# A change to a kernel

A Trainium2 kernel in Tile. Each change is traced through the code before it is run; then its result is given, and at the end why.

## The inputs

From the reference program:

~~~python
D_MODEL = 2048
BATCH = 1
SEQ = 256
DEPTH = 1
GRID_W = 64
MEM_LEN = 256
ATT_HEAD_DIM = 128
ATT_WIDTH = D_MODEL // 2
ATT_HEADS = ATT_WIDTH // ATT_HEAD_DIM
ATT_KV_HEADS = 2
Q_BLOCK = 128
ROPE_THETA = 10000.0
ML_WIDTH = D_MODEL - ATT_WIDTH
ML_HEADS = 4
ML_V_DIM = ML_WIDTH // ML_HEADS
ML_QK_DIM = ML_V_DIM // 2
ML_CHUNK = 64
MIX_WIDTH = ATT_WIDTH + ML_WIDTH
IN_SPLITS = (ATT_WIDTH, ATT_KV_HEADS * ATT_HEAD_DIM, ATT_KV_HEADS * ATT_HEAD_DIM,
             ML_HEADS * ML_QK_DIM, ML_HEADS * ML_QK_DIM, ML_WIDTH, ML_WIDTH,
             2 * ML_HEADS, 2 * ML_HEADS)
IN_TOTAL = sum(IN_SPLITS)
XA_HEADS = 4
XA_HEAD_DIM = D_MODEL // XA_HEADS
PEER_HEADS = 8
PEER_NKEYS = 128
PEER_EXPERTS = PEER_NKEYS * PEER_NKEYS
PEER_TOPK = 16
PEER_QDIM = 256
PEER_BLOCK = 128
ALPHA = (2.0 * DEPTH) ** 0.25
BETA = (8.0 * DEPTH) ** -0.25
LN_EPS = 1e-5
RMS_EPS = 1e-6
kernel_name = "hybrid_attn_mlstm_peer_encoder"
_first_inputs = setup_inputs
~~~

The reference program's inputs, by name, type and shape:

~~~text
x: float32 [1, 256, 2048]
mem: float32 [1, 256, 2048]
w_in: float32 [1, 2048, 4624]
b_igate: float32 [1, 2, 4]
b_fgate: float32 [1, 2, 4]
att_q_norm: float32 [1, 128]
att_k_norm: float32 [1, 128]
ml_norm: float32 [1, 1024]
w_out: float32 [1, 2048, 2048]
ln1_g: float32 [1, 2048]
ln1_b: float32 [1, 2048]
xa_wq: float32 [1, 2048, 2048]
xa_wk: float32 [1, 2048, 2048]
xa_wv: float32 [1, 2048, 2048]
xa_wo: float32 [1, 2048, 2048]
ln2_g: float32 [1, 2048]
ln2_b: float32 [1, 2048]
peer_wq: float32 [1, 2048, 2048]
peer_subkeys: float32 [1, 8, 2, 128, 128]
peer_u: float32 [1, 16384, 2048]
peer_v: float32 [1, 16384, 2048]
ln3_g: float32 [1, 2048]
ln3_b: float32 [1, 2048]
~~~

## The kernel

This version passes the check below. Parts that the changes do not touch are left out, as marked.

~~~python
import math
from collections import deque
from contextlib import ExitStack
import concourse.bass as bass
import concourse.tile as tile
from concourse import mybir
from concourse.masks import make_identity
F32 = mybir.dt.float32
F32R = mybir.dt.float32r
U32 = mybir.dt.uint32
I32 = mybir.dt.int32
BF16 = mybir.dt.bfloat16
AF = mybir.ActivationFunctionType
ALU = mybir.AluOpType
AX = mybir.AxisListType
P = 128
T = 256
NT = 2
D = 2048
KT = D // P
ALPHA = 2.0 ** 0.25
LN_EPS = 1e-5
RMS_EPS = 1e-6
NEG = -1.0e30
HEADS = 8
NQ = 32
LEAD = 11
VPACE = 3.6
LAG = 3
VFROM = 14
ROW = 258
FAR = 65536.0
CAPS = (52, 31, 31)
BASE = (0, CAPS[0], CAPS[0] + CAPS[1])
PLACES = sum(CAPS) * P
STAGES = ((16, (4, 2, 2)), (40, (13, 7, 7)), (72, (25, 14, 14)), (96, (34, 19, 19)), (112, (40, 23, 23)), (128, CAPS))
def body(tc, x, xT, memT, w_inA, w_inB, b_igate, b_fgate, att_q_norm, att_k_norm, ml_norm, w_out,
         ln1_g, ln1_b, xa_wq, xa_wk, xa_wv, xa_wo, ln2_g, ln2_b, lncol,
         peer_wq, subkeysT, peer_uT, peer_v, ln3_g, ln3_b, cos_t, sin_t, out,
         dbg=None, nq=NQ):
    nc = tc.nc
    V, S, G, PE = nc.vector, nc.scalar, nc.gpsimd, nc.tensor
    dbg = dbg or {}
    def dump(name, ap):
        if name in dbg:
            nc.sync.dma_start(dbg[name], ap)
    ctx = ExitStack()
    def pool(name, bufs=1, space=None, stack=ctx):
        kw = {"space": space} if space is not None else {}
        return stack.enter_context(tc.tile_pool(name=name, bufs=bufs, **kw))
    PS = bass.MemoryType.PSUM
    cp = pool("const")
    opB_p = pool("opB")
    acc_p = pool("acc")
    raw_p = pool("raw", 5)
    hi_p = pool("hi", 3)
    lo_p = pool("lo", 3)
    ps_tp = pool("ps_tp", 2, PS)
    ps_ms = pool("ps_ms", 2, PS)
    ps_pj = pool("ps_pj", 4, PS)
    dram = pool("dram", 1, bass.MemoryType.DRAM)
    def tp_tile(name):
        return ps_tp.tile([P, 512], F32, name=name, tag="tp")
    def ms_tile(name):
        return ps_ms.tile([P, 512], F32, name=name, tag="ms")
    def pj_tile(name):
        return ps_pj.tile([P, 512], F32, name=name, tag="pj")
    def raw_tile(name):
        return raw_p.tile([P, 2048], F32, name=name, tag="raw")
    S.preload_act_table_set("natural_log_exp_and_others")
    ident = cp.tile([P, P], F32, name="ident")
    make_identity(nc, ident)
    iota = cp.tile([P, P], F32, name="iota")
    G.iota(iota, [[1, P]], channel_multiplier=0, allow_small_or_imprecise_dtypes=True)
    eps_c = cp.tile([P, 2], F32, name="eps_c")
    G.memset(eps_c[:, 0:1], RMS_EPS)
    G.memset(eps_c[:, 1:2], LN_EPS)
    def copy_on(eng, dst, src):
        if eng == 0:
            S.copy(dst, src)
        else:
            V.tensor_copy(dst, src)
    def split(hi, lo, src):
        S.copy(hi, src)
        V.tensor_tensor(lo, src, hi.bitcast(F32), ALU.subtract)
    def rsqrt(dst, src, scale, eps_ap, tmp_pool, n, nm):
        v = tmp_pool.tile([P, n], F32, name=f"rsv_{nm}", tag=f"rsv{n}")
        t = tmp_pool.tile([P, n], F32, name=f"rst_{nm}", tag=f"rst{n}")
        V.tensor_scalar(v, src, scale, eps_ap, ALU.mult, ALU.add)
        S.activation(t, v, AF.Ln)
        S.activation(dst, t, AF.Exp, scale=-0.5)
        V.tensor_tensor(t, dst, dst, ALU.mult)
        V.tensor_tensor(t, t, v, ALU.mult)
        V.tensor_scalar(t, t, -0.5, 1.5, ALU.mult, ALU.add)
        V.tensor_tensor(dst, dst, t, ALU.mult)
    def new_op(p, nm):
        return (p.tile([P, KT, T], F32R, name=nm + "_h", tag="oph"),
                p.tile([P, KT, T], F32R, name=nm + "_l", tag="opl"))
    def op_chunk(op, src, kg, nm, parts=1):
        xs = raw_tile(f"{nm}s{kg}")[:, :1024].rearrange("p (k t) -> p k t", k=4)
        n = 4 // parts
        for i in range(parts):
            k = slice(i * n, i * n + n)
            nc.sync.dma_start(xs[:, k, :], src[kg][:, k, :])
            ko = slice(kg * 4 + i * n, kg * 4 + i * n + n)
            split(op[0][:, ko, :], op[1][:, ko, :], xs[:, k, :])
    def proj_gen(op, w, width, nm, consumer, ps_tile=None, before=None):
        ps = [(ps_tile or pj_tile)(f"{nm}_ps{t}") for t in range(NT)]
        for kg in range(4):
            if before is not None:
                before(kg)
            raw = raw_tile(f"{nm}_r{kg}").rearrange("p (k c) -> p k c", k=4)[:, :, :width]
            if before is not None and kg == 0:
                for k2 in range(4):
                    nc.scalar.dma_start(raw[:, k2, :], w[kg][:, k2, :])
            else:
                nc.sync.dma_start(raw, w[kg])
            for k2 in range(2):
                hi = hi_p.tile([P, 1024], F32R, name=f"{nm}_h{kg}{k2}", tag="hi")
                lo = lo_p.tile([P, 1024], F32R, name=f"{nm}_l{kg}{k2}", tag="lo")
                hv = hi.rearrange("p (k c) -> p k c", k=2)[:, :, :width]
                lv = lo.rearrange("p (k c) -> p k c", k=2)[:, :, :width]
                if before is not None and kg == 0:
                    for kk in range(2):
                        split(hv[:, kk, :], lv[:, kk, :], raw[:, 2 * k2 + kk, :])
                else:
                    split(hv, lv, raw[:, 2 * k2:2 * k2 + 2, :])
                for kk in range(2):
                    k = kg * 4 + k2 * 2 + kk
                    st, sp = k == 0, k == KT - 1
                    for t in range(NT):
                        s = slice(t * P, (t + 1) * P)
                        PE.matmul(ps[t][:, :width], op[0][:, k, s], hv[:, kk, :], start=st, stop=False)
                        PE.matmul(ps[t][:, :width], op[1][:, k, s], hv[:, kk, :], start=False, stop=False)
                    for t in range(NT):
                        s = slice(t * P, (t + 1) * P)
                        PE.matmul(ps[t][:, :width], op[0][:, k, s], lv[:, kk, :], start=False, stop=sp)
            if kg == 3:
                late.append(lambda: consumer(ps))
            yield
    late = deque()
    side = deque()
    def flush():
        while late:
            late.popleft()()
    def step(n, q=side, fl=True):
        if fl:
            flush()
        while n > 0 and q:
            if next(q[0], "end") == "end":
                q.popleft()
            else:
                n -= 1
    def proj(*a, n=0, **k):
        g = proj_gen(*a, **k)
        for i, _ in enumerate(g):
            step(n, fl=i < 3)
    def proj_pair(a, b, lead):
        ga, gb = proj_gen(*a), proj_gen(*b)
        for g, n in ((ga, lead), (gb, lead), (ga, 4 - lead), (gb, 4 - lead)):
            for _ in range(n):
                next(g)
                flush()
    st1 = ExitStack()
    opA_p = pool("opA", 1, None, st1)
    st2 = ExitStack()
    ap_ = pool("attn", 1, None, st2)
    ap2 = pool("attn2", 2, None, st2)
    lnc = opA_p.tile([P, 4, KT], F32, name="lnc")
    xop = new_op(opA_p, "xT")
    bgate = ap_.tile([P, 16], F32, name="bgate")
    tabc = ap_.tile([P, 2, NT, P], F32, name="tabc")
    tabs = ap_.tile([P, 2, NT, P], F32, name="tabs")
    mixop = new_op(opB_p, "mixT")
    hA = acc_p.tile([P, NT, D], F32, name="hA", tag="acc")
    hm = hA[:, :, 0:1024]
    mk = ap_.tile([P, NT, 512], F32, name="mk")
    mva = ap_.tile([P, NT, 4, 257], F32, name="mva")
    so = ap_.tile([P, NT, 1024], F32, name="so")
    gt = ap_.tile([P, NT, 16], F32, name="gt")
    G.memset(mva[:, :, :, 256:257], 1.0)
    def to_hA(c0):
        def f(ps):
            for t in range(NT):
                copy_on(t, hA[:, t, c0:c0 + 512], ps[t])
        return f
    def softmax_rows(sp, p, nblk, scale, nm):
        mx = ap2x.tile([P, nblk], F32, name=f"mx{nm}", tag=f"mx{nblk}")
        ls = ap2x.tile([P, nblk], F32, name=f"ls{nm}", tag=f"ls{nblk}")
        V.tensor_reduce(mx, sp, AX.X, ALU.max)
        V.tensor_scalar(mx, mx, -scale, None, ALU.mult)
        for j in range(nblk):
            S.activation(p[:, j, :], sp[:, j, :], AF.Exp, bias=mx[:, j:j + 1], scale=scale,
                         accum_out=ls[:, j:j + 1])
        V.reciprocal(ls, ls)
        for j in range(nblk):
            V.tensor_scalar(p[:, j, :], p[:, j, :], ls[:, j:j + 1], None, ALU.mult)
    ap2x = ap2
    def rope(parts, heads, nm):
        nh_ = len(heads)
        ss = ap_.tile([P, NT, nh_], F32, name=f"ss{nm}")
        for tt in range(NT):
            for i, h in enumerate(heads):
                scr = ap2.tile([P, 256], F32, name=f"sq{nm}{tt}{h}", tag="sq")
                S.activation(scr[:, :P], hA[:, tt, h * P:(h + 1) * P], AF.Square,
                             accum_out=ss[:, tt, i:i + 1])
            yield
        rs = ap_.tile([P, NT, nh_], F32, name=f"rs{nm}")
        rsqrt(rs.rearrange("p a b -> p (a b)"), ss.rearrange("p a b -> p (a b)"),
              1.0 / P, eps_c[:, 0:1], ap_, NT * nh_, nm)
        for tt in range(NT):
            i0 = 0
            for h0, nh, w_ in parts:
                qv = hA[:, tt, h0 * P:(h0 + nh) * P].rearrange("p (h f) -> p h f", h=nh)
                V.tensor_tensor(qv, qv, rs[:, tt, i0:i0 + nh].unsqueeze(2).to_broadcast([P, nh, P]), ALU.mult)
                t1 = ap2.tile([P, 4, P], F32, name=f"rt1_{tt}{h0}", tag="rt1", bufs=1)[:, :nh]
                t2 = ap2.tile([P, 4, P], F32, name=f"rt2_{tt}{h0}", tag="rt2")[:, :nh]
                q6 = qv.rearrange("p h (g a f) -> p h g a f", g=2, a=2)
                t6 = t2.rearrange("p h (g a f) -> p h g a f", g=2, a=2)
                s6 = tabs[:, w_, tt].rearrange("p (g a f) -> p g a f", g=2, a=2)
                for g_ in range(2):
                    for hf in range(2):
                        V.tensor_tensor(t6[:, :, g_, hf, :], q6[:, :, g_, 1 - hf, :],
                                        s6[:, g_, hf, :].unsqueeze(1).to_broadcast([P, nh, 32]), ALU.mult)
                V.tensor_tensor(t1, qv, tabc[:, w_, tt].unsqueeze(1).to_broadcast([P, nh, P]), ALU.mult)
                V.tensor_tensor(qv, t1, t2, ALU.add)
                i0 += nh
                yield
    kT = ap_.tile([P, 2, T], F32, name="kT")
    def gqa(hps):
        def heads_T(dst, h0, nm):
            tp = tp_tile(nm)
            for j in range(2):
                for tt in range(NT):
                    PE.transpose(tp[:, j * T + tt * P:j * T + (tt + 1) * P],
                                 hA[:, tt, (h0 + j) * P:(h0 + j + 1) * P], ident)
            V.tensor_copy(dst.rearrange("p a b -> p (a b)"), tp)
# ... lines 238 to 241 left out
        for hp in hps:
            kv = hp // 2
            qT = ap2.tile([P, 2, T], F32, name=f"qT{hp}", tag="qT")
# ... lines 245 to 247 left out
            for tt in range(NT):
# ... lines 249 to 252 left out
                p = ap2.tile([P, 2, T], F32, name=f"gp{hp}{tt}", tag=f"gp{tt}", bufs=1)
# ... lines 254 to 257 left out
            for j in range(2):
# ... lines 259 to 263 left out
                pT = ap2.tile([P, 2, T], F32, name=f"gpT{hp}{j}", tag="pT")
# ... lines 265 to 272 left out
    def mgates():
        V.tensor_tensor(gt, gt, bgate.unsqueeze(1).to_broadcast([P, NT, 16]), ALU.add)
        az = ap_.tile([P, NT, 8], F32, name="az")
# ... lines 276 to 287 left out
        nM = ap_.tile([4, 2, T], F32, name="nM")
# ... lines 289 to 291 left out
        def dr(a, d):
            return a[:, d, :] if d == 0 else a[:, d, ::-1]
# ... lines 294 to 304 left out
        col = ap_.tile([P, 2, 2, NT, 4], F32, name="gcol")
# ... lines 306 to 312 left out
        sel = ap_.tile([4, 4, P], F32, name="sel")
        V.tensor_copy(sel, ident[:4, :4].unsqueeze(2).to_broadcast([4, 4, P]))
        msk = ap_.tile([P, 2, P], F32, name="msk")
# ... lines 316 to 320 left out
        ml.update(nM=nM, col=col, sel=sel, msk=msk)
        mss = ap_.tile([P, NT, 4], F32, name="mss")
        ml.update(hm=hm, mss=mss)
        yield
    def mlstm(h):
        nM, col, sel, msk, hm, mss = (ml[k] for k in ("nM", "col", "sel", "msk", "hm", "mss"))
        qkT = ap2.tile([P, 2, T], F32, name=f"mqkT{h}", tag="mqkT")
# ... lines 328 to 336 left out
        sS = ap2.tile([P, 2, T], F32, name=f"msS{h}", tag="msS", bufs=1)
        S.activation(sS.rearrange("p a b -> p (a b)"), sT, AF.Copy, scale=P ** -0.5)
        yield
        W = []
        for d in range(2):
            bc = tp_tile(f"mbc{h}{d}")
            PE.matmul(bc[:, :T], sel[:, h, :], nM[:, d, :], start=True, stop=True)
            dd = ap2.tile([P, 3, P], F32, name=f"mD{h}{d}", tag="mD")
# ... lines 345 to 355 left out
        for tt in range(NT):
            ps = []
            for d in range(2):
# ... lines 359 to 363 left out
                r = ap2.tile([P, 1], F32, name=f"mr{h}{tt}{d}", tag=f"mr{d}")
# ... lines 365 to 372 left out
            scr = ap2.tile([P, 256], F32, name=f"msq{h}{tt}", tag="sq")
            S.activation(scr, hv, AF.Square, accum_out=mss[:, tt, h:h + 1])
            yield
    def mlstm_out():
        hm, mss = ml["hm"], ml["mss"]
        rs = ap_.tile([P, NT, 4], F32, name="mrs")
# ... lines 379 to 394 left out
    def log_sigmoid(dst, src, tmp):
        S.activation(tmp, src, AF.Abs)
        S.activation(tmp, tmp, AF.Exp, scale=-1.0)
        S.activation(tmp, tmp, AF.Ln, bias=1.0)
        V.scalar_tensor_tensor(dst, src, 0.0, tmp, ALU.min, ALU.subtract)
    def sig(tt, c, src):
        log_sigmoid(so[:, tt, c], src, so[:, tt, c])
        S.activation(so[:, tt, c], so[:, tt, c], AF.Exp)
        V.tensor_tensor(so[:, tt, c], so[:, tt, c], mlrow[:, c], ALU.mult)
    def c_mk(ps):
        for t in range(NT):
            copy_on(t, mk[:, t, :], ps[t])
    def c_mv(h0):
        def f(ps):
            for t in range(NT):
                copy_on(t, mva[:, t, h0:h0 + 2, 0:256], ps[t].rearrange("p (a b) -> p a b", a=2))
        return f
    def c_g(ps):
        for t in range(NT):
            V.tensor_copy(gt[:, t, :], ps[t][:, 248:264])
        side.append(mgates())
        for t in range(NT):
            sig(t, slice(776, 1024), ps[t][:, 0:248])
    def c_mo(c0, w):
        def f(ps):
            for t in range(NT):
                sig(t, slice(c0, c0 + w), ps[t][:, :w])
        return f
# ... lines 423 to 442 left out
    def xchunk(kg):
        op_chunk(xop, xT, kg, "x", 4 if kg == 0 else 1)
        if kg == 3:
            small_loads()
# ... lines 447 to 469 left out
    res = acc_p.tile([P, NT, D], F32, name="res1", tag="acc")
    for tt in range(NT):
        nc.sync.dma_start(res[:, tt, :], x[0, tt * P:(tt + 1) * P, :])
    def add_res(bn, blk):
        def f(ps):
            c = slice(blk * 512, (blk + 1) * 512)
            for t in range(NT):
                V.scalar_tensor_tensor(res[:, t, c], res[:, t, c], ALPHA, ps[t], ALU.mult, ALU.add)
                V.bn_stats(bn[:, t, blk, :], res[:, t, c])
        return f
    def ln_stats(bn, nm, pl):
        mv = pl.tile([P, NT, 2], F32, name=f"mv{nm}", tag="lnmv")
        rs = pl.tile([P, NT], F32, name=f"lrs{nm}", tag="lnrs")
        nb = pl.tile([P, NT], F32, name=f"lnb{nm}", tag="lnnb")
        for t in range(NT):
            V.bn_aggr(mv[:, t, :], bn[:, t])
        rsqrt(rs, mv[:, :, 1], 1.0, eps_c[:, 1:2], pl, NT, f"ln{nm}")
        V.scalar_tensor_tensor(nb, mv[:, :, 0], -1.0, rs, ALU.mult, ALU.mult)
        return rs, nb, mv
    def ln_to_op(op, bn, li_, nm, pl, pl2):
        rs, nb, mv = ln_stats(bn, nm, pl)
        for blk in range(4):
# ... lines 492 to 494 left out
            for kp in range(2):
                tp = tp_tile(f"{nm}tp{blk}{kp}")
                tm = pl2.tile([P, 2, T], F32, name=f"{nm}tm{blk}{kp}", tag="lntm")
# ... lines 498 to 509 left out
    def ln_res(g_row, b_row, nm):
        gr = raw_tile(f"{nm}g")
        br = raw_tile(f"{nm}b")
        nc.sync.dma_start(gr, g_row.to_broadcast([P, D]))
        nc.sync.dma_start(br, b_row.to_broadcast([P, D]))
        for t in range(NT):
            for blk in range(4):
                c = slice(blk * 512, (blk + 1) * 512)
                V.tensor_tensor(res[:, t, c], res[:, t, c], gr[:, c], ALU.mult)
                V.tensor_tensor(res[:, t, c], res[:, t, c], br[:, c], ALU.add)
                yield
    bn1 = cr_.tile([P, NT, 4, 6], F32, name="bn1")
# ... lines 522 to 531 left out
    ckT = cr_.tile([P, KT, T], F32, name="ckT")
    cv = cr_.tile([P, NT, D], F32, name="cv")
    def block_T(dst, ps, nm):
        kb = cr2.tile([P, NT, 512], F32, name=f"kb{nm}", tag="kb")
        for t in range(NT):
            copy_on(t, kb[:, t, :], ps[t])
        for kp in range(2):
            tp = tp_tile(f"{nm}btp{kp}")
            for j in range(2):
                for tt in range(NT):
                    PE.transpose(tp[:, j * T + tt * P:j * T + (tt + 1) * P],
                                 kb[:, tt, (kp * 2 + j) * P:(kp * 2 + j + 1) * P], ident)
            copy_on(kp, dst[:, kp * 2:kp * 2 + 2, :], tp.rearrange("p (a b) -> p a b", a=2))
# ... lines 545 to 547 left out
    def c_v(blk):
        def f(ps):
            for t in range(NT):
                copy_on(t, cv[:, t, blk * 512:(blk + 1) * 512], ps[t])
        return f
# ... lines 553 to 558 left out
    def cross_head(h):
        def f(ps):
            qT = cr2.tile([P, 4, T], F32, name=f"cqT{h}", tag="cqT")
# ... lines 562 to 567 left out
            p = cr2.tile([P, 2, T], F32, name=f"cp{h}", tag="cp")
# ... lines 569 to 574 left out
            pT = cr2.tile([P, 2, T], F32, name=f"cpT{h}", tag="cpT")
# ... lines 576 to 586 left out
    table = dram.tile([PLACES, ROW], F32, name="table")
    res_d = dram.tile([P, NT, D], F32, name="res_d")
    zr = cr_.tile([P, ROW], F32, name="zr")
    G.memset(zr, 0.0)
    for h in range(4):
        proj(x1op, xa_wq[h], 512, f"wq{h}", cross_head(h))
        if h < 3:
            lo, hi = STAGES[-2][1][h], CAPS[h]
            r0 = (BASE[h] + lo) * P
            nc.sync.dma_start(table[r0:r0 + (hi - lo) * P, :].rearrange("(p r) w -> p r w", p=P),
                              zr.unsqueeze(1).to_broadcast([P, hi - lo, ROW]))
    flush()
    bn2 = cr_.tile([P, NT, 4, 6], F32, name="bn2")
# ... lines 600 to 612 left out
    ghp = [stG.enter_context(tc.tile_pool(name="gh", bufs=LEAD - 4, side="right"))]
    ghp0 = stG0.enter_context(tc.tile_pool(name="gh0", bufs=4, side="right"))
    sm_ = pool("small", 1, None, stU)
    gd = dram.tile([P, 16, 16, P], F32, name="gate_dram")
# ... lines 617 to 623 left out
    slT = ta.tile([P, 3, T], F32, name="slT")
    tvs = [ta.tile([P, 16, 16], F32, name=f"tv{t}") for t in range(NT)]
    tis = [ta.tile([P, 16, 16], U32, name=f"ti{t}") for t in range(NT)]
    def top16(vals, idx, src, scratch):
        V.max(vals[:, 0:8], src)
        V.max_index(idx[:, 0:8], vals[:, 0:8], src)
        V.match_replace(scratch, vals[:, 0:8], src, -3.0e38)
        V.max(vals[:, 8:16], scratch)
        V.max_index(idx[:, 8:16], vals[:, 8:16], scratch)
    def topk1(blk, tt, sS):
        for j in range(4):
            scr = ta2.tile([P, P], F32, name=f"scr{blk}{tt}{j}", tag="scr")
            top16(tvs[tt][:, blk * 4 + j, :], tis[tt][:, blk * 4 + j, :], sS[:, j, :], scr)
            if j % 2:
                yield
    def c_pq(blk):
        def f(ps):
# ... lines 641 to 652 left out
            for tt in range(NT):
# ... lines 654 to 657 left out
                sS = ta2.tile([P, 4, P], F32, name=f"psS{blk}{tt}", tag="psS")
# ... lines 659 to 664 left out
    def Ugen(q, early=True):
        def done(h):
            g = (ghp0 if q < 4 else ghp[0]).tile([P, NT, 512], F32, name=f"gh{q}", tag="gh")
            for t in range(NT):
                S.activation(g[:, t, :], h[t], AF.Gelu)
            ghs[q] = g
            if q == nq - 1:
                tc.keep_in_program_order(S.preload_act_table_set("natural_log_exp_and_others"))
        return proj_gen(x2op, peer_uT[q], 512, f"u{q}", done, ps_tile=pj_tile if early else ms_tile)
    def topk2(tt):
        iF, jF, bS = (ta2.tile([P, HEADS, 16], F32, name=f"{n}{tt}", tag=n) for n in ("iF", "jF", "bS"))
        tf = ta2.tile([P, 16, 16], F32, name=f"tf{tt}", tag="tf", bufs=1)
# ... lines 677 to 679 left out
        for hp in range(4):
            pos = ta2.tile([P, 2, 16], U32, name=f"pos{tt}{hp}", tag="pos")
            for j in range(2):
                h = hp * 2 + j
                cand = ta2.tile([P, 16, 16], F32, name=f"cand{tt}{h}", tag="cand")
                V.tensor_tensor(cand, tvv[:, h, 0, :].unsqueeze(2).to_broadcast([P, 16, 16]),
                                tvv[:, h, 1, :].unsqueeze(1).to_broadcast([P, 16, 16]), ALU.add)
                scr = ta2.tile([P, 256], F32, name=f"scc{tt}{h}", tag="scc")
                top16(bS[:, h, :], pos[:, j, :], cand.rearrange("p a b -> p (a b)"), scr)
                yield
            ab = ta2.tile([P, 2, 2, 16], U32, name=f"ab{tt}{hp}", tag="ab")
            V.tensor_scalar(ab[:, 0], pos, 4, None, ALU.logical_shift_right)
            V.tensor_scalar(ab[:, 1], pos, 15, None, ALU.bitwise_and)
            abf = ta2.tile([P, 2, 2, 16], F32, name=f"abf{tt}{hp}", tag="abf")
            V.tensor_copy(abf, ab)
            for c, dst in ((0, iF), (1, jF)):
                eq = ta2.tile([P, 32, 16], F32, name=f"eq{tt}{hp}{c}", tag="eq", bufs=1)
# ... lines 697 to 702 left out
        mxs = ta2.tile([P, HEADS], F32, name=f"mxs{tt}", tag="mxs")
# ... lines 704 to 714 left out
    def gates(tt):
        pend = deque()
        def finish():
            tch, t4, stg, ohs = pend.popleft()
            gp = (tp_tile if t4 % 2 else ms_tile)(f"gp{tch}_{t4}")
            for t1, (ohj, ohi) in enumerate(ohs):
                PE.matmul(gp[:, t1 * P:(t1 + 1) * P], ohj, ohi, start=True, stop=True)
            S.copy(stg[:, :, t4 * 4:(t4 + 1) * 4].rearrange("p i t -> p t i"),
                   gp.rearrange("p (t i) -> p t i", t=4))
            if t4 == 3:
                nc.scalar.dma_start(gd[:, :, tch, :], stg.rearrange("p (g i) t -> p g (i t)", g=16))
        for tch in range(tt * 8, tt * 8 + 8):
            stg = stgp.tile([P, P, 16], F32, name=f"stg{tch}", tag="stg")
            for t4 in range(4):
                ohs = []
                for t1 in range(4):
                    t = tch * 16 + t4 * 4 + t1
                    ohj = toh.tile([P, P], F32, name=f"ohj{t}", tag="ohj")
                    ohi = toh.tile([P, P], F32, name=f"ohi{t}", tag="ohi")
# ... lines 734 to 746 left out
    before_m = sm_.tile([P, P], BF16, name="before_m")
    ones_m = sm_.tile([P, P], BF16, name="ones_m")
    G.memset(ones_m, 1.0)
    here = sm_.tile([P, 1], F32, name="here")
    G.iota(here, [[0, 1]], channel_multiplier=1, allow_small_or_imprecise_dtypes=True)
    V.tensor_scalar(before_m, iota, here, None, ALU.is_gt)
    zero8 = sm_.tile([P, 8], F32, name="zero8")
    G.memset(zero8, 0.0)
    run0 = sm_.tile([P, 3], F32, name="run0")
    need = sm_.tile([P, len(STAGES), 3], F32, name="need")
    chk = sm_.tile([P, len(STAGES), 3], F32, name="chk")
    for k in range(3):
        G.memset(run0[:, k:k + 1], BASE[k] * P - FAR)
        for n, (_, tiles) in enumerate(STAGES):
            G.memset(need[:, n, k:k + 1], (BASE[k] + tiles[k]) * P - FAR)
    vat = sm_.tile([P, 4, ROW - T], I32, name="vat")
    G.iota(vat.rearrange("p (ip ii) w -> p ip ii w", ip=2), [[256, 2], [1, 2], [512, 2]], base=0, channel_multiplier=2)
    idx = sm_.tile([P, 4 * NQ], U32, name="idx")
# ... lines 765 to 767 left out
    def lead_step(n, k):
        step(n)
        if not side and late_gates[0] < NT:
            side2.append(gates(late_gates[0]))
            late_gates[0] += 1
            if late_gates[0] < NT:
                side.append(topk2(late_gates[0]))
        step(k, side2)
# ... lines 776 to 797 left out
    run = [run0]
# ... lines 799 to 802 left out
    def route(g):
        gr_ = raw_tile(f"G{g}")
        (nc.sync if g else G).dma_start(gr_, gd[:, g].rearrange("p c w -> p (c w)"))
        gg = gr_.rearrange("p (c i t) -> p c i t", c=16, i=8)
        Gt[g] = gg
        cnt = rtp.tile([P, NT, 8], F32, name=f"cnt{g}", tag="cnt")
        V.tensor_reduce(cnt, gg.rearrange("p (n c) i t -> p n i c t", n=NT), AX.XY, ALU.max)
        V.tensor_scalar(cnt, cnt, 0.0, None, ALU.is_gt)
        M = rtp.tile([P, 3, 8], BF16, name=f"M{g}", tag="M")
        V.tensor_tensor(M[:, 0], cnt[:, 0], cnt[:, 1], ALU.mult)
        V.tensor_tensor(M[:, 1:3], cnt, M[:, 0].unsqueeze(1).to_broadcast([P, NT, 8]), ALU.subtract)
        return M
    def places(g, M):
# ... lines 816 to 819 left out
        inc = rtp.tile([P, 3, 8], F32, name=f"inc{g}", tag="inc")
        for k in range(3):
            V.tensor_tensor_scan(inc[:, k], pp[:, 24 + 8 * k:32 + 8 * k], zero8, run[0][:, k:k + 1], ALU.add, ALU.add)
        end = rtp.tile([P, 3], F32, name=f"end{g}", tag="end")
        V.tensor_copy(end, inc[:, :, 7])
        run[0] = end
        for n, (rows, _) in enumerate(STAGES):
            if rows == 8 * g + 8:
                V.tensor_copy(chk[:, n], inc[:, :, 7])
        V.tensor_tensor(inc.rearrange("p k i -> p (k i)"), inc.rearrange("p k i -> p (k i)"), pp[:, 24:48], ALU.subtract)
        V.tensor_tensor(inc.rearrange("p k i -> p (k i)"), inc.rearrange("p k i -> p (k i)"), pp[:, 0:24], ALU.add)
        V.tensor_tensor(inc, inc, M, ALU.mult)
        pf = rtp.tile([P, 8], F32, name=f"pf{g}", tag="pf")
        V.tensor_reduce(pf, inc.rearrange("p k i -> p i k"), AX.X, ALU.add)
        V.tensor_scalar(idx[:, g * 8:g * 8 + 8], pf, FAR, None, ALU.add)
    def Agen(q):
        if q == 0:
            M = route(0)
            for _ in range(7):
                yield
            places(0, M)
        gg = Gt[q // 2]
        for b in range(2):
            r = rowp.tile([P, 2, ROW], F32, name=f"row{q}_{b}", tag="row")
            V.tensor_scalar(r[:, :, T:ROW].bitcast(I32), vat[:, 2 * b:2 * b + 2, :], 1024 * q, None, ALU.add)
            tp = tp_tile(f"ta{q}_{b}")
            for a in range(2):
                for t in range(NT):
                    ins = PE.transpose(tp[:, a * T + t * P:a * T + (t + 1) * P],
                                       ghs[q][:, t, (2 * b + a) * P:(2 * b + a + 1) * P], ident)
                    if a == t == 0 and q <= LEAD:
                        tc.keep_in_program_order(ins)
            for a in range(2):
                V.tensor_tensor(r[:, a, :T].rearrange("p (c t) -> p c t", c=16),
                                tp[:, a * T:(a + 1) * T].rearrange("p (c t) -> p c t", c=16),
                                gg[:, :, (q % 2) * 4 + 2 * b + a, :], ALU.mult)
            for a in range(2):
                i = 4 * q + 2 * b + a
                ins = G.indirect_dma_start(out=table, out_offset=bass.IndirectOffsetOnAxis(ap=idx[:, i:i + 1], axis=0),
                                           in_=r[:, a, :], in_offset=None, bounds_check=PLACES - 1, oob_is_err=False)
                tc.declare_no_dep(ins.ins, group="table", reason="places of their own")
                tc.add_to_no_dep_group("table", ins.ins)
                scat.append(ins.ins)
            if b == 1 and q + 2 < nq:
                if q % 2 == 0:
                    Ms[0] = route(q // 2 + 1)
                else:
                    places(q // 2 + 1, Ms[0])
            yield
        ghs.pop(q)
        yield
    bn3 = sm_.tile([P, NT, 4, 6], F32, name="bn3")
    v_rows = peer_v.rearrange("q h a p b d -> (q h a p b) d")
    def widen():
        if len(wide) == 4 and done_a[0] >= 4:
            stG0.close()
            wide.extend([pool("vrows1", 4, None, stV)] * 4)
        if len(wide) == 8 and done_a[0] == min(done_u[0], nq):
            stG.close()
            ghp[0] = stV.enter_context(tc.tile_pool(name="gh2", bufs=4, side="right", reuse_waits="tile"))
            wide.extend([stV.enter_context(tc.tile_pool(name="vrows2", bufs=LEAD - 8, side="right",
                                                        reuse_waits="tile"))] * (LEAD - 8))
    def v_tile(name):
        nv[0] += 1
        return wide[nv[0] % len(wide)].tile([P, 1024], F32, name=name, tag="v")
    def Vstage(n, lo, hi):
        order = []
        for k in range(3):
            m = hi[k] - lo[k]
            for s in range(lo[k], hi[k], 2):
                w = min(2, hi[k] - s)
                at = (s - lo[k] + 0.5 * w) / m
                order.append((0.8 * at if k == 1 else 0.2 + 0.8 * at if k == 2 else 0.05 + 0.9 * at, k, s, w))
        order.sort()
        fin = n == len(STAGES) - 1
        for half in range(2):
            if fin and half == 1:
                order.sort(key=lambda x: (x[1] != 1, x[1], x[2]))
            first, last = {}, {}
            for _, k, s, w in order:
                for t in ((0, 1) if k == 0 else (k - 1,)):
                    first.setdefault(t, (k, s))
                    last[t] = (k, s + w - 1)
            o = [[pj_tile(f"o{n}{half}{t}{c}") for c in range(2)] for t in range(NT)]
            for _, k, s0, w in order:
                nm = f"{n}{half}{k}{s0}"
                ar = arp.tile([P, 2, ROW], F32, name=f"ar{nm}", tag="ar")[:, :w]
                r0 = (BASE[k] + s0) * P
                ins = nc.sync.dma_start(ar, table[r0:r0 + w * P, :].rearrange("(p g) w -> p g w", p=P))
                rows = scat[covered[0]:STAGES[n][0]]
                covered[0] = STAGES[n][0]
                tc.declare_no_dep(ins.ins, group="table", keep=rows, reason="other places")
                for x in rows:
                    tc.add_manual_dep(ins.ins, x.name, sync_data, reason="rows of the table")
                tc.add_to_no_dep_group("table", ins.ins)
                c0, cw = ((0, T), (0, P), (P, P))[k]
                ah = ahp.tile([P, 2, T], F32R, name=f"ah{nm}", tag="ah")
                al = ahp.tile([P, 2, T], F32R, name=f"al{nm}", tag="al")
                split(ah[:, :w, :cw], al[:, :w, :cw], ar[:, :, c0:c0 + cw])
                for a in range(w):
                    v = v_tile(f"v{nm}{a}")
                    G.indirect_dma_start(out=v, out_offset=None, in_=v_rows,
                                         in_offset=bass.IndirectOffsetOnAxis(
                                             ap=ar[:, a, T + half:T + half + 1].bitcast(U32), axis=0),
                                         bounds_check=4 * NQ * 2 * P - 1, oob_is_err=False)
                    vh = hi_p.tile([P, 1024], F32R, name=f"vh{nm}{a}", tag="hi")
                    vl = lo_p.tile([P, 1024], F32R, name=f"vl{nm}{a}", tag="lo")
                    split(vh, vl, v)
                    ts = (0, 1) if k == 0 else (k - 1,)
                    for i, (l, r) in enumerate(((ah, vh), (al, vh), (ah, vl))):
                        for t in ts:
                            l_ = l[:, a, t * P:(t + 1) * P] if k == 0 else l[:, a, :P]
                            for c in range(2):
                                PE.matmul(o[t][c], l_, r[:, c * 512:(c + 1) * 512],
                                          start=first[t] == (k, s0 + a) and i == 0,
                                          stop=last[t] == (k, s0 + a) and i == 2)
                    for t in ts:
                        if last[t] == (k, s0 + a):
                            add_out(t, half, o[t], n == 0, fin)
                            if fin and half == 1:
                                ln_out(t)
                    yield 1.38 * len(ts)
    def add_out(t, half, o, first, stats):
        for c in range(2):
            dd = slice(half * 1024 + c * 512, half * 1024 + (c + 1) * 512)
            if first:
                V.scalar_tensor_tensor(res[:, t, dd], res[:, t, dd], ALPHA, o[c], ALU.mult, ALU.add)
            else:
                V.tensor_tensor(res[:, t, dd], res[:, t, dd], o[c], ALU.add)
            if stats:
                V.bn_stats(bn3[:, t, half * 2 + c, :], res[:, t, dd])
    def ln_out(t, nm=""):
        mv = sm_.tile([P, 2], F32, name=f"mvo{nm}{t}")
        rs = sm_.tile([P, 1], F32, name=f"rso{nm}{t}")
        V.bn_aggr(mv, bn3[:, t])
        rsqrt(rs, mv[:, 1:2], 1.0, eps_c[:, 1:2], sm_, 1, f"o{nm}{t}")
        for blk in range(4):
            c = slice(blk * 512, (blk + 1) * 512)
            r = res[:, t, c]
            V.scalar_tensor_tensor(r, r, mv[:, 0:1], gr[:, c], ALU.subtract, ALU.mult)
            V.scalar_tensor_tensor(r, r, rs, br[:, c], ALU.mult, ALU.add)
            nc.sync.dma_start(out[0, t * P:(t + 1) * P, c], r)
    done_u, done_a, st_n = [LEAD], [0], [0]
    cur_a, cur_v = [None], [None]
    credit = [0.0]
    steps, listed = [0], {}
    def a_step(n):
        while n > 0:
            if cur_a[0] is None:
                if done_a[0] >= min(done_u[0], nq):
                    return
                cur_a[0] = Agen(done_a[0])
            if next(cur_a[0], "end") == "end":
                cur_a[0] = None
                done_a[0] += 1
            else:
                n -= 1
    def v_step(us):
        credit[0] = min(credit[0] + us, 12.0)
        steps[0] += 1
        for n, (rows, _) in enumerate(STAGES):
            if 4 * done_a[0] >= rows:
                listed.setdefault(n, steps[0])
        while credit[0] > 0:
            if cur_v[0] is None:
                if st_n[0] == len(STAGES) or steps[0] < listed.get(st_n[0], 10 ** 6) + LAG:
                    return
                lo = STAGES[st_n[0] - 1][1] if st_n[0] else (0, 0, 0)
                cur_v[0] = Vstage(st_n[0], lo, STAGES[st_n[0]][1])
                st_n[0] += 1
            got = next(cur_v[0], None)
            if got is None:
                cur_v[0] = None
            else:
                credit[0] -= got
    for q in range(LEAD, nq):
        for i, _ in enumerate(Ugen(q, q < VFROM)):
            flush()
            a_step(3 if len(wide) == 4 else 2)
            if i < 2:
                widen()
            v_step(VPACE if q >= VFROM else 0.0)
        done_u[0] = q
    flush()
    done_u[0] = nq
    gr, br = raw_tile("l3g"), raw_tile("l3b")
    nc.sync.dma_start(gr, ln3_g.to_broadcast([P, D]))
    nc.sync.dma_start(br, ln3_b.to_broadcast([P, D]))
    while done_a[0] < nq:
        a_step(3)
        v_step(4.0)
    e = len(STAGES) - 1
    V.tensor_tensor(chk[:, :e], chk[:, :e], need[:, :e], ALU.is_lt)
    V.tensor_tensor(chk[:, e], chk[:, e], need[:, e], ALU.is_gt)
    over = sm_.tile([P, 1], F32, name="over")
    V.tensor_reduce(over, chk, AX.XY, ALU.max)
    flag = sm_.tile([P, 1], I32, name="flag")
    V.tensor_copy(flag, over)
    while cur_v[0] is not None or st_n[0] < len(STAGES):
        v_step(12.0)
    more = nc.values_load(flag[0:1, 0:1], min_val=0, max_val=1)
    with tc.If(more > 0):
        for t in range(NT):
            nc.sync.dma_start(res[:, t, :], res_d[:, t, :])
        for q in range(nq):
            if q % 2 == 0:
                gx = raw_tile(f"Gx{q}")
                nc.sync.dma_start(gx, gd[:, q // 2].rearrange("p c w -> p (c w)"))
                gg = gx.rearrange("p (c i t) -> p c i t", c=16, i=8)
            gh = ghp[0].tile([P, NT, 512], F32, name=f"ghx{q}", tag="gh")
            def done(h, gh=gh):
                for t in range(NT):
                    S.activation(gh[:, t, :], h[t], AF.Gelu)
            for _ in proj_gen(x2op, peer_uT[q], 512, f"ux{q}", done, ps_tile=ms_tile):
                flush()
            flush()
            ah = hi_p.tile([P, 4, T], F32R, name=f"ahx{q}", tag="hi")
            al = lo_p.tile([P, 4, T], F32R, name=f"alx{q}", tag="lo")
            for b in range(2):
                tp = tp_tile(f"tx{q}_{b}")
                r = rowp.tile([P, 2, ROW], F32, name=f"rowx{q}_{b}", tag="row")
                for a in range(2):
                    for t in range(NT):
                        PE.transpose(tp[:, a * T + t * P:a * T + (t + 1) * P],
                                     gh[:, t, (2 * b + a) * P:(2 * b + a + 1) * P], ident)
                for a in range(2):
                    V.tensor_tensor(r[:, a, :T].rearrange("p (c t) -> p c t", c=16),
                                    tp[:, a * T:(a + 1) * T].rearrange("p (c t) -> p c t", c=16),
                                    gg[:, :, (q % 2) * 4 + 2 * b + a, :], ALU.mult)
                split(ah[:, 2 * b:2 * b + 2, :], al[:, 2 * b:2 * b + 2, :], r[:, :, :T])
            for half in range(2):
                o = [[pj_tile(f"x{q}{half}{t}{c}") for c in range(2)] for t in range(NT)]
                for a in range(4):
                    v = v_tile(f"vx{q}{half}{a}")
                    nc.sync.dma_start(v, peer_v[q, half, a // 2][:, a % 2, :])
                    vh = hi_p.tile([P, 1024], F32R, name=f"vhx{q}{half}{a}", tag="hi")
                    vl = lo_p.tile([P, 1024], F32R, name=f"vlx{q}{half}{a}", tag="lo")
                    split(vh, vl, v)
                    for i, (l, rr) in enumerate(((ah, vh), (al, vh), (ah, vl))):
                        for t in range(NT):
                            for c in range(2):
                                PE.matmul(o[t][c], l[:, a, t * P:(t + 1) * P], rr[:, c * 512:(c + 1) * 512],
                                          start=a == 0 and i == 0, stop=a == 3 and i == 2)
                for t in range(NT):
                    add_out(t, half, o[t], q == 0, q == nq - 1)
        for t in range(NT):
            ln_out(t, "x")
    stV.close()
    stU.close()
    ctx.close()
_OUTS = [((1, 256, 2048), 'float32')]
def _rope_tables():
    import numpy as np
    t = np.arange(256)
    inv = (np.float32(10000.0) ** (-np.arange(32, dtype=np.float32) / np.float32(32))).astype(np.float32)
    ang_r = (t // 64).astype(np.float32)[:, None] * inv
    ang_c = (t % 64).astype(np.float32)[:, None] * inv
    cos = np.concatenate([np.cos(ang_r), np.cos(ang_r), np.cos(ang_c), np.cos(ang_c)], 1)
    sin = np.concatenate([-np.sin(ang_r), np.sin(ang_r), -np.sin(ang_c), np.sin(ang_c)], 1)
    return cos.astype(np.float32), sin.astype(np.float32)
def _layout(inputs):
    import numpy as np
    a = {k: np.asarray(v) for k, v in inputs.items()}
    def blocks(w, width):
        return w.reshape(4, 4, P, -1, width).transpose(3, 0, 2, 1, 4)
    def cols(m):
        return m[0].T.reshape(4, 4, P, T).transpose(0, 2, 1, 3)
    r = {"x": a["x"], "xT": cols(a["x"]), "memT": cols(a["mem"]),
         "w_inA": blocks(a["w_in"][0][:, :4096], 512), "w_inB": blocks(a["w_in"][0][:, 4096:], 264)}
    for n in ("b_igate", "b_fgate", "att_q_norm", "att_k_norm", "ml_norm"):
        r[n] = a[n]
    r["w_out"] = blocks(a["w_out"][0], 512)
    for n in ("ln1_g", "ln1_b"):
        r[n] = a[n]
    for n in ("xa_wq", "xa_wk", "xa_wv", "xa_wo"):
        r[n] = blocks(a[n][0], 512)
    for n in ("ln2_g", "ln2_b"):
        r[n] = a[n]
    r["lncol"] = np.stack([a[n].reshape(KT, P).T for n in ("ln1_g", "ln1_b", "ln2_g", "ln2_b")], 1)
    r["peer_wq"] = blocks(a["peer_wq"][0], 512)
    r["subkeysT"] = a["peer_subkeys"][0].reshape(16, P, P).transpose(2, 0, 1)
    r["peer_uT"] = a["peer_u"][0].reshape(NQ, 512, 4, 4, P).transpose(0, 2, 4, 3, 1)
    r["peer_v"] = a["peer_v"][0].reshape(NQ, 2, 2, P, 2, 1024).transpose(0, 4, 1, 3, 2, 5)
    for n in ("ln3_g", "ln3_b"):
        r[n] = a[n]
    r["cos"], r["sin"] = _rope_tables()
    return {n: np.ascontiguousarray(v) for n, v in r.items()}
def kernel(**inputs):
    import numpy as _np
    import concourse.bacc as _bacc
    import concourse.tile as _tile
    from concourse import mybir as _mybir
    from concourse.bass_utils import run_bass_kernel_spmd as _run
    nc = _bacc.Bacc("TRN2", target_bir_lowering=False, num_devices=1)
    arrays, args = {}, []
    for name, a in _layout(inputs).items():
        arrays[f"in_{name}_dram"] = a
        args.append(nc.dram_tensor(f"in_{name}_dram", a.shape, _mybir.dt.from_np(a.dtype), kind="ExternalInput").ap())
    for i, (shape, dtype) in enumerate(_OUTS):
        dt = _mybir.dt.from_np(_np.dtype(dtype))
        args.append(nc.dram_tensor(f"out_{i}_dram", shape, dt, kind="ExternalOutput").ap())
    with _tile.TileContext(nc, schedule_with_timeline_sim=True) as tc:
        body(tc, *args)
    r = _run(nc, [arrays], core_ids=[0])
    got = tuple(r.results[0][f"out_{i}_dram"] for i in range(len(_OUTS)))
    return got[0]
~~~

## The check

Each version is built for the chip and then run in the instruction-level simulator with its race detector on. The run must end, and the outputs must be finite and agree with the reference within bounds. A version can fail by a data race, a semaphore race, a deadlock, NaN or inf, wrong values, a read of memory that it has not written, or a refusal by the build. The simulator fills memory that was never written with NaN and refuses most reads of bytes that still belong to an earlier tile. Tile gives a tile its slot at its first write; tiles of one tag take their slots in the order in which the code first writes them, while other ready work may be reordered; a deadlock over slots is found when the kernel is built.

## Change 1, to the kernel above

~~~diff
--- before.py
+++ after.py
@@ -33,7 +33,7 @@
 CAPS = (52, 31, 31)
 BASE = (0, CAPS[0], CAPS[0] + CAPS[1])
 PLACES = sum(CAPS) * P
-STAGES = ((16, (4, 2, 2)), (40, (13, 7, 7)), (72, (25, 14, 14)), (96, (34, 19, 19)), (112, (40, 23, 23)), (128, CAPS))
+STAGES = ((16, (6, 4, 4)), (40, (13, 7, 7)), (72, (25, 14, 14)), (96, (34, 19, 19)), (112, (40, 23, 23)), (128, CAPS))
 def body(tc, x, xT, memT, w_inA, w_inB, b_igate, b_fgate, att_q_norm, att_k_norm, ml_norm, w_out,
          ln1_g, ln1_b, xa_wq, xa_wk, xa_wv, xa_wo, ln2_g, ln2_b, lncol,
          peer_wq, subkeysT, peer_uT, peer_v, ln3_g, ln3_b, cos_t, sin_t, out,
~~~

### Trace

1. The diff has one hunk. `STAGES[0]` goes from `(16, (4, 2, 2))` to `(16, (6, 4, 4))`. Through it change: `need[:, 0, k]`, the `order` list of stages 0 and 1, the `table` rows that each reads, and which scatters those reads wait for. No tile, tag, shape or bank changes. The zero fill uses `STAGES[-2]`, which is unchanged.

2. Coverage. Stage 0 now has `lo=(0,0,0)`, `hi=(6,4,4)`. Stage 1 has `lo=(6,4,4)`, `hi=(13,7,7)`, so m = 7, 3, 3. The last pair of an odd m has `w = min(2, hi-s) = 1`, and `[:, :w]` handles it. Stages 0 and 1 together cover 13, 7, 7 tiles exactly once, as before. No gap and no double count.

3. Accumulation flags. For stage 0, `first` and `last` follow the sorted order. The keys are k0 at 0.20, 0.50, 0.80; k1 at 0.20, 0.60; k2 at 0.40, 0.80. Ties fall to k. Each t gets one start at `i == 0` of its first tile and one stop at its last, and `s + w - 1` equals the final `s0 + a`. Banks: four `pj` tiles per half, as the pool holds. That is closed by the same recomputed dictionaries.

4. Are 6, 4, 4 tiles filled after 16 rows? Sixteen rows are 16 * 128 = 2048 experts. Each token tile makes 128 * 8 * 16 = 16384 choices over 16384 experts. With even spreading an expert is used by one tile with p = 0.632. Both tiles: 0.40 * 2048, about 818 places, against 768. One tile only: 0.2325 * 2048, about 476, against 512. Under independence p(1-p) cannot exceed 0.25, so 512 is the ceiling of the expectation. CAPS of 52, 31, 31 fit the same estimate (51.1, 29.8, 29.8). A shortfall of some tens of places in kinds 1 and 2 is therefore likely.

5. What does a shortfall do to the result? `chk[:, :e] is_lt need[:, :e]` gives 1, `over` is 1, and `tc.If(more > 0)` is taken. It reloads `res` from `res_d`, recomputes all 32 blocks from `gd`, `peer_uT` and `peer_v`, and `ln_out(t, "x")` writes `out` again. It reads neither `table` nor `idx`. So numbers taken too early do not survive in the output.

6. Are the early reads themselves ordered? The read keeps `rows = scat[0:16]` only. The missing 36 or so places come from rows 16 and 17 or thereabouts, at about 30 per row, thus from Agen(4). Those scatters carry `declare_no_dep`, so no direct wait exists. This is the open question.

7. Trip count. Agen(0) takes 10 items, each later one 3. From q = 11, `a_step(3)` runs until `widen()` lengthens `wide`, which needs done_a at 4 and comes only at i < 2: nine U steps; then 2 per step. Stage 0 gets credit only at q >= 14, after twelve U steps, when done_a is 8. Agen(4) is emitted before any stage 0 read. The places short are in the last pairs, k1 s=2 and k2 s=2, fifth and sixth in the order, emitted later still.

8. Indirect order: a `row` tile's reuse makes VectorE wait for the earlier scatter's completion, and the DMA page of the Trainium skill says the full increment means the data landed. Later `ar` reads reuse a slot released only after `split` and the gathers that take their index from `ar`; the subtraction of `split` is VectorE work after those row writes in code order. That chain orders Agen(4)'s writes before the fifth and sixth reads if `rowp` and `arp` are shallow. Their depths are on lines left out, and the scheduler may hoist a ready read, so the chain is not proved.

9. If a read did run early, `table` bytes there would be unwritten NaN. The late position in step 7 makes that less likely.

10. Waits: stage 1 still keeps `scat[16:40]`, since `covered` goes by rows and not tiles. No wait cycle is added: the scatters have no direct wait for stage reads, and a stage read keeps only scatters that come earlier in the code.

11. Forecast: the fallback is likely to be entered and to give right values. The riskiest new access is the stage 0 read of k1 and k2 tile 3 against the scatters of rows 16 and 17. It is covered by slot reuse of `row` and `ar` rather than by a declared dependency. A pass is slightly favoured, with a data race as the main alternative.

Verdict before the run: it passes the check (chance of passing: 52 in 100).

### Result

The version failed with a data race.

~~~text
RaceCondition: Single-core race (core 0)
READ(table_4201) without proper synchronization with prior op WRITE(table_4201) that updates DMASW1_49 to 48, but this READ only waited on DMASW1_49 >= 32. Both are SDMA packets (numbered per (queue, engine) ring, over the whole run, in the order their producers registered them): prior is packet #17 on SWDGE queue 0 (qPoolDynamic) engine 1; current is packets on HWDGE queue of SP (qSPDynamicHW) engines 0,1,2,3,4,5,6,7,8,9,10,11,12,13,14,15 (#219 on engine 0): different DMA queues, and nothing but a waited semaphore orders packets across queues. Remedy: wait the earlier DMA's semaphore before i [cut]
Prior Instruction I-10465 :  PL DMACopy wait:S[DVE_49]>=1630 out=[dt.float32@table_4201_set:[[258, 14592], [1, 258]]] in=[dt.float32@row4_0_10454_set:[[516, 128], [1, 258]], dt.uint32@idx_6507_set+16:[[128, 128], [1, 1]], R[Pool_val_14591_10463]] queue=qPoolDynamic mode=Copy oob_is_err=False cce_op=AluOpType.bypass single_packet=False ant_dge_precooked=False  update:S[DMASW1_49]+=16
Current Instruction I-11311 :  SP DMACopy out=[dt.float32@ar0012_11310_set:[[516, 128], [1, 516]]] in=[dt.float32@table_4201_set+1783296:[[516, 128], [1, 516]]] queue=qSPDynamicHW mode=Copy oob_is_err=True cce_op=AluOpType.bypass single_packet=False ant_dge_precooked=True  update:S[DMAHW7_49]+=16
~~~

## Trying a fix

Step 6 found it. The prior write I-10465 is `row4_0` through `idx`+16, row 16. The read I-11311, `ar0012`, starts at 1783296 / 258 = 6912 = (52 + 2) * 128 and waited for 32, not 48. Stage 0's tiles need 24 rows, the next multiple of eight.

~~~diff
--- before.py
+++ after.py
@@ -34,5 +34,5 @@
 BASE = (0, CAPS[0], CAPS[0] + CAPS[1])
 PLACES = sum(CAPS) * P
-STAGES = ((16, (6, 4, 4)), (40, (13, 7, 7)), (72, (25, 14, 14)), (96, (34, 19, 19)), (112, (40, 23, 23)), (128, CAPS))
+STAGES = ((24, (6, 4, 4)), (40, (13, 7, 7)), (72, (25, 14, 14)), (96, (34, 19, 19)), (112, (40, 23, 23)), (128, CAPS))
 def body(tc, x, xT, memT, w_inA, w_inB, b_igate, b_fgate, att_q_norm, att_k_norm, ml_norm, w_out,
          ln1_g, ln1_b, xa_wq, xa_wk, xa_wv, xa_wo, ln2_g, ln2_b, lncol,
~~~

The first read now keeps `scat[0:24]`. By step 4's rates, 24 rows fill about 1227 and 714 places against 768 and 512, so rows from 24 on should write beyond these tiles. `places(2)` records `chk`, and stage 1 keeps `scat[24:40]`. Stage 0 is listed only at `done_a` 6, so all 24 scatters exist. No slot or bank is added; the remaining risk is a later wait or ordering fault hidden by this one. Chance of passing: 91 in 100.

The patched version passed the check.

The run confirms that stage 0 with 6, 4, 4 tiles passes when its reads wait for rows 0 to 23; the patched version was not run on a chip. The patch cures the fault for these inputs and keeps the change. It gives up overlap of stage 0's reads with the scatters of rows 16 to 23. The fill counts rest on even spreading; by them the later `STAGES` entries need no mending.

## Why change 1 failed

The rule that decides the case is in the message and on the Trainium skill's DMA page: across queues, only a waited completion semaphore orders DMAs. Dropping the edges that `declare_no_dep` drops as "other places" is harmless only while no dropped scatter writes the places read, or while another completion wait orders it.

Before the change that held by a margin: kind 1 read 256 places against about 476 expected after 16 rows.

On a chip (not run) the early read can be stale. The same shortfall makes `chk` less than `need`, so the original `more > 0` branch would recompute the output. Harm to the result is therefore unclear.

The trace in hindsight. Step 8's chain did not hold in the built program, where the read had waited for only 32; the pool depths are on left-out lines, so what broke it cannot be told: "That chain orders Agen(4)'s writes before the fifth and sixth reads if `rowp` and `arp` are shallow". It admitted the chain was unproved, yet step 11 called the read "covered by slot reuse". A declared-independent pair that shares bytes needs a certain wait, and step 4's 476 against 512 already pointed to the overlap.

Step 9 took the emission order of step 7 as comfort; the SP read is on another queue than the Pool scatter. Step 6 is also loose: `covered[0]` becomes 16 at the first read, so for this fifth read `rows` is empty. It relies on what SP had already waited for.

Step 1 is false where it lists "which scatters those reads wait for" among the changes: that set goes by `STAGES[n][0]`, still 16 and 40 in the failing version, so the tiles grew and the waits did not. The patched version moves stage 0's 16 to 24. In step 7, under step 3's own tie rule, k2 s=2 is seventh, after k0 s=4.

Step 5's fallback argument concerns final values and cannot answer a race check. The worry in step 9, unwritten bytes, has the same root; with 24 rows awaited the expected counts leave it no room.

To carry over. When a staged read of scattered rows takes more tiles, compare its places with what the scatters it explicitly waits for will have filled. If the places exceed that fill, treat each scatter outside the awaited set that writes into them as a race, unless a certain completion wait is found.
